# Start-up pipeline of the first product: finer a12 steps, interleaved s2 steps, split x loads, and reordered ScalarE and VectorE work

A Trainium2 kernel in raw Bass, reviewed for correctness before it was run.

## The reference

~~~python
import math
import jax, jax.numpy as jnp
from jax import lax
import numpy as np
D_MODEL = 1024
BATCH = 1
SEQ = 1024
DEPTH = 1
N_MIXERS = 4
EPS = 1e-6
LN_EPS = 1e-5
CHUNK = 128
D_FF = 4 * D_MODEL
GM_WIDTH = 2 * D_MODEL
GM_GROUPS = 8
GM_GDIM = GM_WIDTH // GM_GROUPS
S5_WIDTH = D_MODEL
S5_GROUP = 16
S5_GROUPS = S5_WIDTH // S5_GROUP
S5_STATE = 64
S5_DT_MIN = 1e-3
S5_DT_MAX = 1e-1
RET_HEADS = max(4, D_MODEL // 256)
RET_DK = D_MODEL // RET_HEADS
RET_DV = 2 * RET_DK
RET_QD = RET_HEADS * RET_DK
RET_VD = RET_HEADS * RET_DV
ROPE_BASE = 10000.0
SC_WIDTH = D_MODEL
CONV_WIDTH = 3
kernel_name = "interleaved_hybrid_gmlp_s5_retnet_shortconv"
def _n_uses(m):
    return len(range(m, DEPTH, N_MIXERS))
def rms_norm(x, g):
    xf = x.astype(jnp.float32)
    y = xf * lax.rsqrt(jnp.mean(xf * xf, axis=-1, keepdims=True) + EPS)
    return (y * g.astype(jnp.float32)).astype(x.dtype)
def gmlp_mixer(h, w_in, ln_g, w_s, b_s, w_out):
    b, l, _ = h.shape
    z = jax.nn.gelu(h @ w_in)
    u, v = jnp.split(z, 2, axis=-1)
    vf = v.astype(jnp.float32)
    mu = jnp.mean(vf, axis=-1, keepdims=True)
    var = jnp.mean(jnp.square(vf - mu), axis=-1, keepdims=True)
    v = ((vf - mu) * lax.rsqrt(var + LN_EPS) * ln_g.astype(jnp.float32)).astype(h.dtype)
    v = v.reshape(b, l // CHUNK, CHUNK, GM_GROUPS, GM_GDIM)
    causal = jnp.tril(jnp.ones((CHUNK, CHUNK), dtype=bool))
    ws = jnp.where(causal[None], w_s, jnp.zeros_like(w_s))
    sv = jnp.einsum('gts,bnsge->bntge', ws, v) + b_s.T[None, None, :, :, None]
    return (u * sv.reshape(b, l, GM_WIDTH)) @ w_out
def _complex_combine(e1, e2):
    a1r, a1i, b1r, b1i = e1
    a2r, a2i, b2r, b2i = e2
    return (a2r * a1r - a2i * a1i,
            a2r * a1i + a2i * a1r,
            a2r * b1r - a2i * b1i + b2r,
            a2r * b1i + a2i * b1r + b2i)
def s5_mixer(h, w_in, log_dt, a_re, a_im, b_re, b_im, c_re, c_im, d_skip, w_glu):
    f32 = jnp.float32
    b, l, _ = h.shape
    u = (h @ w_in).astype(f32)
    dt = jnp.exp(log_dt.astype(f32))[:, None]
    ar, ai = a_re.astype(f32), a_im.astype(f32)
    mag = jnp.exp(ar * dt)
    ang = ai * dt
    abar_r, abar_i = mag * jnp.cos(ang), mag * jnp.sin(ang)
    den = ar * ar + ai * ai
    nr, ni = abar_r - 1.0, abar_i
    cr = (nr * ar + ni * ai) / den
    ci = (ni * ar - nr * ai) / den
    br, bi = b_re.astype(f32), b_im.astype(f32)
    bbar_r = cr[..., None] * br - ci[..., None] * bi
    bbar_i = cr[..., None] * bi + ci[..., None] * br
    cre, cim = c_re.astype(f32), c_im.astype(f32)
    uc = u.reshape(b, l // CHUNK, CHUNK, S5_GROUPS, S5_GROUP).transpose(1, 0, 2, 3, 4)
    def step(carry, u_chunk):
        hr0, hi0 = carry
        bu_r = jnp.einsum('gpm,bcgm->bcgp', bbar_r, u_chunk)
        bu_i = jnp.einsum('gpm,bcgm->bcgp', bbar_i, u_chunk)
        a_r = jnp.broadcast_to(abar_r, bu_r.shape)
        a_i = jnp.broadcast_to(abar_i, bu_i.shape)
        pr, pi, sr, si = lax.associative_scan(_complex_combine, (a_r, a_i, bu_r, bu_i), axis=1)
        hr = pr * hr0[:, None] - pi * hi0[:, None] + sr
        hi = pr * hi0[:, None] + pi * hr0[:, None] + si
        y = jnp.einsum('gmp,bcgp->bcgm', cre, hr) - jnp.einsum('gmp,bcgp->bcgm', cim, hi)
        return (hr[:, -1], hi[:, -1]), y
    init = (jnp.zeros((b, S5_GROUPS, S5_STATE), f32), jnp.zeros((b, S5_GROUPS, S5_STATE), f32))
    _, y = lax.scan(step, init, uc)
    y = y.transpose(1, 0, 2, 3, 4).reshape(b, l, S5_WIDTH) + d_skip.astype(f32) * u
    z = jax.nn.gelu(y).astype(h.dtype)
    val, gate = jnp.split(z @ w_glu, 2, axis=-1)
    return val * jax.nn.sigmoid(gate)
def _rotate(t, cos, sin):
    t1, t2 = jnp.split(t, 2, axis=-1)
    return jnp.concatenate([t1 * cos - t2 * sin, t1 * sin + t2 * cos], axis=-1)
def retention_mixer(h, w_in, gn_g, w_out):
    f32 = jnp.float32
    b, l, _ = h.shape
    n = l // CHUNK
    proj = h @ w_in
    q, k, v, g = jnp.split(proj, [RET_QD, 2 * RET_QD, 2 * RET_QD + RET_VD], axis=-1)
    q = q.astype(f32).reshape(b, l, RET_HEADS, RET_DK)
    k = k.astype(f32).reshape(b, l, RET_HEADS, RET_DK)
    v = v.astype(f32).reshape(b, l, RET_HEADS, RET_DV)
    pos = jnp.arange(l, dtype=f32)
    inv_freq = ROPE_BASE ** (-jnp.arange(0, RET_DK, 2, dtype=f32) / RET_DK)
    theta = pos[:, None] * inv_freq[None, :]
    cos, sin = jnp.cos(theta)[:, None, :], jnp.sin(theta)[:, None, :]
    q = _rotate(q, cos, sin)
    k = _rotate(k, cos, sin) * (RET_DK ** -0.5)
    log_g = jnp.log(1.0 - 2.0 ** (-5.0 - jnp.arange(RET_HEADS, dtype=f32)))
    idx = jnp.arange(CHUNK, dtype=f32)
    diff = idx[:, None] - idx[None, :]
    dmask = jnp.where(diff[None] >= 0, jnp.exp(jnp.maximum(diff, 0.0)[None] * log_g[:, None, None]), 0.0)
    xi = jnp.exp((idx[None, :] + 1.0) * log_g[:, None])[..., None]
    zeta = jnp.exp((CHUNK - 1.0 - idx[None, :]) * log_g[:, None])[..., None]
    chunk_decay = jnp.exp(CHUNK * log_g)[:, None, None]
    def to_chunks(t):
        return t.reshape(b, n, CHUNK, RET_HEADS, t.shape[-1]).transpose(1, 0, 3, 2, 4)
    def step(R, qkv):
        qc, kc, vc = qkv
        s = jnp.einsum('bhtd,bhsd->bhts', qc, kc) * dmask
        inner = jnp.einsum('bhts,bhsv->bhtv', s, vc)
        cross = jnp.einsum('bhtd,bhdv->bhtv', qc, R) * xi
        R_new = chunk_decay * R + jnp.einsum('bhsd,bhsv->bhdv', kc * zeta, vc)
        return R_new, inner + cross
    R0 = jnp.zeros((b, RET_HEADS, RET_DK, RET_DV), f32)
    _, o = lax.scan(step, R0, (to_chunks(q), to_chunks(k), to_chunks(v)))
    o = o.transpose(1, 0, 3, 2, 4).reshape(b, l, RET_HEADS, RET_DV)
    mu = jnp.mean(o, axis=-1, keepdims=True)
    var = jnp.mean(jnp.square(o - mu), axis=-1, keepdims=True)
    o = ((o - mu) * lax.rsqrt(var + LN_EPS)).reshape(b, l, RET_VD) * gn_g.astype(f32)
    return (jax.nn.silu(g) * o.astype(h.dtype)) @ w_out
def shortconv_mixer(h, w_in, conv_w, w_out):
    gate_b, gate_c, xin = jnp.split(h @ w_in, 3, axis=-1)
    z = gate_c * xin
    y = lax.conv_general_dilated(z, conv_w, window_strides=(1,), padding=[(CONV_WIDTH - 1, 0)],
                                 dimension_numbers=('NWC', 'WIO', 'NWC'),
                                 feature_group_count=SC_WIDTH)
    return (gate_b * y) @ w_out
def channel_mlp(h, w1, w2):
    return jnp.square(jax.nn.relu(h @ w1)) @ w2
def setup_inputs(seed: int = 0) -> dict:
    key = jax.random.key(seed)
    ks = iter(jax.random.split(key, 40))
    f32 = jnp.float32
    nA, nB, nC, nD = _n_uses(0), _n_uses(1), _n_uses(2), _n_uses(3)
    def nrm(shape, std):
        return jax.random.normal(next(ks), shape, f32) * std
    def gain(shape):
        return 1.0 + 0.02 * jax.random.normal(next(ks), shape, f32)
    x = jax.random.normal(next(ks), (BATCH, SEQ, D_MODEL), f32)
    norm1_g = gain((DEPTH, D_MODEL))
    norm2_g = gain((DEPTH, D_MODEL))
    mlp_w1 = nrm((DEPTH, D_MODEL, D_FF), D_MODEL ** -0.5)
    mlp_w2 = nrm((DEPTH, D_FF, D_MODEL), D_FF ** -0.5)
    final_g = gain((D_MODEL,))
    a_w_in = nrm((nA, D_MODEL, 2 * GM_WIDTH), D_MODEL ** -0.5)
    a_ln_g = gain((nA, GM_WIDTH))
    a_ws = nrm((nA, GM_GROUPS, CHUNK, CHUNK), CHUNK ** -0.5)
    a_bs = gain((nA, GM_GROUPS, CHUNK))
    a_w_out = nrm((nA, GM_WIDTH, D_MODEL), GM_WIDTH ** -0.5)
    b_w_in = nrm((nB, D_MODEL, S5_WIDTH), D_MODEL ** -0.5)
    b_log_dt = jax.random.uniform(next(ks), (nB, S5_GROUPS), f32,
                                  math.log(S5_DT_MIN), math.log(S5_DT_MAX))
    b_a_re = -0.5 + 0.01 * jax.random.normal(next(ks), (nB, S5_GROUPS, S5_STATE), f32)
    b_a_im = (math.pi * jnp.arange(S5_STATE, dtype=f32))[None, None, :] \
        + 0.01 * jax.random.normal(next(ks), (nB, S5_GROUPS, S5_STATE), f32)
    b_b_re = nrm((nB, S5_GROUPS, S5_STATE, S5_GROUP), (2 * S5_GROUP) ** -0.5)
    b_b_im = nrm((nB, S5_GROUPS, S5_STATE, S5_GROUP), (2 * S5_GROUP) ** -0.5)
    b_c_re = nrm((nB, S5_GROUPS, S5_GROUP, S5_STATE), (2 * S5_STATE) ** -0.5)
    b_c_im = nrm((nB, S5_GROUPS, S5_GROUP, S5_STATE), (2 * S5_STATE) ** -0.5)
    b_d = nrm((nB, S5_WIDTH), 1.0)
    b_w_glu = nrm((nB, S5_WIDTH, 2 * D_MODEL), S5_WIDTH ** -0.5)
    c_w_in = nrm((nC, D_MODEL, 2 * RET_QD + 2 * RET_VD), D_MODEL ** -0.5)
    c_gn_g = gain((nC, RET_VD))
    c_w_out = nrm((nC, RET_VD, D_MODEL), RET_VD ** -0.5)
    d_w_in = nrm((nD, D_MODEL, 3 * SC_WIDTH), D_MODEL ** -0.5)
    d_conv_w = nrm((nD, CONV_WIDTH, 1, SC_WIDTH), CONV_WIDTH ** -0.5)
    d_w_out = nrm((nD, SC_WIDTH, D_MODEL), SC_WIDTH ** -0.5)
    return {"x": x, "norm1_g": norm1_g, "norm2_g": norm2_g, "mlp_w1": mlp_w1, "mlp_w2": mlp_w2,
            "final_g": final_g,
            "a_w_in": a_w_in, "a_ln_g": a_ln_g, "a_ws": a_ws, "a_bs": a_bs, "a_w_out": a_w_out,
            "b_w_in": b_w_in, "b_log_dt": b_log_dt, "b_a_re": b_a_re, "b_a_im": b_a_im,
            "b_b_re": b_b_re, "b_b_im": b_b_im, "b_c_re": b_c_re, "b_c_im": b_c_im,
            "b_d": b_d, "b_w_glu": b_w_glu,
            "c_w_in": c_w_in, "c_gn_g": c_gn_g, "c_w_out": c_w_out,
            "d_w_in": d_w_in, "d_conv_w": d_conv_w, "d_w_out": d_w_out}
def reference(x, norm1_g, norm2_g, mlp_w1, mlp_w2, final_g,
              a_w_in, a_ln_g, a_ws, a_bs, a_w_out,
              b_w_in, b_log_dt, b_a_re, b_a_im, b_b_re, b_b_im, b_c_re, b_c_im, b_d, b_w_glu,
              c_w_in, c_gn_g, c_w_out,
              d_w_in, d_conv_w, d_w_out):
    for i in range(DEPTH):
        m, j = i % N_MIXERS, i // N_MIXERS
        hn = rms_norm(x, norm1_g[i])
        if m == 0:
            y = gmlp_mixer(hn, a_w_in[j], a_ln_g[j], a_ws[j], a_bs[j], a_w_out[j])
        elif m == 1:
            y = s5_mixer(hn, b_w_in[j], b_log_dt[j], b_a_re[j], b_a_im[j], b_b_re[j], b_b_im[j],
                         b_c_re[j], b_c_im[j], b_d[j], b_w_glu[j])
        elif m == 2:
            y = retention_mixer(hn, c_w_in[j], c_gn_g[j], c_w_out[j])
        else:
            y = shortconv_mixer(hn, d_w_in[j], d_conv_w[j], d_w_out[j])
        x = x + y.astype(x.dtype)
        x = x + channel_mlp(rms_norm(x, norm2_g[i]), mlp_w1[i], mlp_w2[i]).astype(x.dtype)
    return rms_norm(x, final_g)
_drawn_inputs = setup_inputs
def setup_inputs(seed=0):
    import zlib
    import numpy as np
    out = dict(_drawn_inputs(seed))
    spreads = {}
    factors = {'norm1_g': 3.225, 'norm2_g': 12.56, 'final_g': 7.244, 'a_ln_g': 29.432, 'a_bs': 19.6}
    for name, (base, spread) in spreads.items():
        noise = np.random.default_rng([zlib.crc32(name.encode()), seed]).standard_normal(out[name].shape)
        drawn = base * np.exp(spread * noise) if base else spread * noise
        out[name] = __import__('jax').numpy.asarray(drawn.astype(out[name].dtype))
    for name, factor in factors.items():
        out[name] = (out[name] * factor).astype(out[name].dtype)
    return out
~~~

## The kernel before

This version passed the check below.

Parts that the change does not touch are left out, as marked.

~~~python
from contextlib import ExitStack
import concourse.bass as bass
from concourse import mybir
F32 = mybir.dt.float32
F32R = mybir.dt.float32r
ALU = mybir.AluOpType
ACT = mybir.ActivationFunctionType
P = 128
T = 1024
D = 1024
W = 2 * D
F = 4 * D
GROUPS = 8
NB = 512
MT = T // P
KT = D // P
JT = W // P
BANKS = 8
QT = NB // P
EPS = 1e-6
LN_EPS = 1e-5
SINGLES = 8
DOUBLES = 3
SUMMED = [2, 3, 4, 5, 6, 7]
S_SINGLE = ["a11", "a12", "s2", "s1", "s3", "s4", "a22"]
S_DOUBLE = ["a11", "s1", "s2", "s4", "s3", "a12", "a22"]
COMBOS = ["a12", "s2", "s1", "s3", "s4", "a22"]
STEPPED = {0: ["a11", "s2", "s1"], 4: ["a11", "a12", "s2", "s1", "a22"]}
REGIONS = ["a11", "a12", "a22", "s2", "s3", "s4", "s1"]
BLOCKS = ["c11", "c22", "c12", "c21"]
CHAIN_START = {0, 1, 3}
CHAIN_START_DOUBLE = {0, 1, 5}
def kind(n):
    return "v" if n < 2 else "u" if n < 4 else "hid"
def slot(n, pos):
    return 7 * n + pos + (7 if n >= 4 else 0)
def slot_double(d, pos):
# ... lines 38 to 61 left out
RIGHT_PLACE = {0: "b11", 1: "b21", 2: "b21", 3: "b11", 4: "b12", 5: "b22", 6: "b21"}
RIGHT_PLACE_SUMS = {0: "b11", 1: "b21", 2: "b12", 3: "b21", 4: "b11", 5: "b22", 6: "b21"}
SUM_OF = {2: "t2", 3: "t1", 4: "t3", 6: "t4"}
# ... lines 65 to 67 left out
def trunk(nc, x, norm1_g, norm2_g, mlp_w1, mlp_w2, final_g, a_w_in, a_ln_g, a_ws, a_bs, a_w_out, out):
# ... lines 69 to 75 left out
    with ExitStack() as ctx:
        def at(name, shape, offset, dt=F32):
            return nc.alloc_sbuf_tensor_at(name, shape, dt, offset=offset)
        def sem(name):
            return ctx.enter_context(nc.semaphore(name))
        BASE = 4224
        REGION = 16384
        HALF = 8192
# ... lines 84 to 169 left out
        ps = ctx.enter_context(nc.psum_tensor("banks", [P, BANKS, NB], F32))
        sums_dram = nc.dram_tensor("sums", [len(SUMMED), 7, P, QT * NB], F32).ap()
        v_dram = nc.dram_tensor("v_blocks", [2, 4, P, QT * NB], F32).ap()
        scale_dram = nc.dram_tensor("row_scales", [MT, P], F32).ap()
        t_dram = nc.dram_tensor("right_sums", [4, P, QT * NB], F32).ap()
        y_dram = nc.dram_tensor("y_blocks", [4, NB, NB], F32).ap()
# ... lines 176 to 190 left out
            kb = 1 - kb
            c = D * (n - 4) + NB * fb
            return w1_fours[:, kb, :, c:c + NB]
        def weight_double(d, h, b):
            kb, fb = int(b[1]) - 1, int(b[2]) - 1
            source, first = (w_out_v, 8 * h) if d == 0 else (w2_v, 16 * (d - 1) + 8 * h)
            return source[:, first + 4 * kb:first + 4 * kb + 4, NB * fb:NB * (fb + 1)]
        def summed_of(d, h):
            return (2, 4, 6)[d] + h
        x_landed = {b: sem(f"x_landed_{b}") for b in ("a11_left", "a11_right", "a12", "a21", "a22")}
        quarter_landed = [sem(f"quarter_landed{i}") for i in range(4)]
        pair_landed = {(b, h): sem(f"pair_landed_{b}_{h}") for b in ("b11", "b12", "b22") for h in range(2)}
        left3_landed = sem("left3_landed")
        rows_landed = {b: sem(f"rows_landed_{b}") for b in BLOCKS}
        spare_landed = sem("spare_landed")
        v12_landed = sem("v12_landed")
        g1_landed = sem("g1_landed")
        gains_landed = sem("gains_landed")
        ws_landed = sem("ws_landed")
        bias_landed = sem("bias_landed")
        final_landed = sem("final_landed")
        g2_landed = sem("g2_landed")
        quads_landed = {b: sem(f"quads_landed_{b}") for b in ("a11", "a21", "a12", "a22")}
        pool_quads_landed = {b: sem(f"pool_quads_landed_{b}") for b in ("a21", "a12", "a22")}
        y_turned = sem("y_turned")
        y_scaled = sem("y_scaled")
# ... lines 217 to 226 left out
        low_done = sem("low_done")
        combo_high = sem("combo_high")
        first_rounded = sem("first_rounded")
        combo_low = sem("combo_low")
# ... lines 231 to 275 left out
        def left_buffer(d, half):
            turn = half + (14 if d == 2 else 0)
            return turn % 3
        def left_index(d, half):
            b = left_buffer(d, half)
# ... lines 281 to 295 left out
        Y_FINAL = {"c12": 3, "c22": 4, "c11": 5, "c21": 6}
# ... lines 297 to 307 left out
        def filled(eng, what, bank):
            eng.wait_ge(full[bank], fill[what, bank] + 1)
        def emptied(eng, what, bank):
            eng.wait_ge(drained[bank], fill[what, bank] + 1)
        def y_final(eng, blk):
            for bank in set_of(slot_double(0, Y_FINAL[blk])):
                emptied(eng, ("double", 0, Y_FINAL[blk]), bank)
        def combo_count(n, s, k=3):
            before = ["a11"] + COMBOS
            before = sum(4 if b in STEPPED[n] else 1 for b in before[:before.index(s)])
            return (16 if n == 4 else 0) + before + (k if s in STEPPED[n] else 0) + 1
        def high_count(n, s, k=3):
            return combo_count(n, s, k) - 1
        def combo_sum_count(n, s, k=3):
            if n == 0:
                return {"s2": k + 1, "s1": 5, "s4": 6}[s]
            return {"s3": 6 + k + 1, "s2": 10 + k + 1, "s1": 14 + k + 1, "s4": 18 + k + 1}[s]
        def u_scaled_count(n, blk):
            return 3 * (n - 2) + BLOCKS.index(blk) + 1
        block = ctx.enter_context(nc.Block())
        @block.tensor
        def _(pe):
            def begin_fill(what, bank):
                fill[what, bank] = fills[bank]
                if fills[bank]:
                    pe.wait_ge(drained[bank], fills[bank])
                fills[bank] += 1
            def products(bank, stat_high, stat_low, mov_high, mov_low, start, stop, begins):
# ... lines 336 to 345 left out
            def single_unit(n, pos, k):
                s = S_SINGLE[pos]
                if n in (0, 4):
                    if s in STEPPED[n]:
                        pe.wait_ge(combo_low, combo_count(n, s, k))
                    elif k == 0:
                        pe.wait_ge(combo_low, combo_count(n, s))
                pe.wait_ge(low_done, unit(n, pos, k) + 1)
                e = k % 4
                for m in range(4):
# ... lines 356 to 361 left out
                    if kind(n) == "v":
                        products(bank, high[s][:, k, c], low[s][:, k, c], ring_high[e][:, :], ring_low[e][:, :],
                                 start, stop, m == 0)
                    else:
                        products(bank, ring_high[e][:, c], ring_low[e][:, c], high[s][:, k, :], low[s][:, k, :],
                                 start, stop, m == 0)
            def first_unit():
                banks = set_of(slot(0, 0))
                rows_high, rows_low = high["a11"][:, 0, :], low["a11"][:, 0, :]
                pe.wait_ge(first_rounded, 1)
                pe.wait_ge(high_done, unit(0, 0, 0) + 1)
                for m in range(4):
                    begin_fill(("product", 0, 0), banks[m])
                    c = slice(m * P, (m + 1) * P)
                    mm = nc.tensor.matmul(ps[:, banks[m], :], rows_high[:, c], walked(ring_high[0][:, :]), start=True,
                                          stop=False, skip_group_check=True)
                    if m == 0:
                        mm.then_inc(unit_begun, 1)
                pe.wait_ge(combo_low, 1)
                for m in range(4):
                    c = slice(m * P, (m + 1) * P)
                    nc.tensor.matmul(ps[:, banks[m], :], rows_low[:, c], walked(ring_high[0][:, :]), start=False,
                                     stop=False, skip_group_check=True)
                pe.wait_ge(low_done, unit(0, 0, 0) + 1)
                for m in range(4):
                    c = slice(m * P, (m + 1) * P)
                    nc.tensor.matmul(ps[:, banks[m], :], rows_high[:, c], walked(ring_low[0][:, :]), start=False,
                                     stop=False, skip_group_check=True)
            def double_unit(d, pos, k):
                pe.wait_ge(low_done, unit_double(d, pos, k) + 1)
                e = (k + 2) % 4
                left, right = (0, 1) if left_first(d, pos, k) else (1, 0)
# ... lines 394 to 401 left out
            def last_units():
                for m in range(4):
                    bank = set_of(slot_double(2, 6))[m]
                    c = slice(m * P, (m + 1) * P)
                    for k in range(4, 8):
                        if m == 0:
                            pe.wait_ge(low_done, unit_double(2, 6, k) + 1)
                        e = pair_entry(2, 6, k)
                        left, right = (0, 1) if left_first(2, 6, k) else (1, 0)
                        products(bank, pair_high[e][:, left, c], pair_low[e][:, left, c],
                                 pair_high[e][:, right, :], pair_low[e][:, right, :], False, k == 7, m == 0)
            def mini(n, blk):
                held = rows[:, 4:8, 0:NB] if blk == "c12" else spare
                banks = chain_set(n) if blk == "c21" else other_set(n)
                fb = int(blk[2]) - 1
                pe.wait_ge(normed, norm_count(n, blk, 3))
                for m in range(4):
                    begin_fill(("mini", n, blk), banks[m])
# ... lines 420 to 423 left out
                    mm.then_inc(full[banks[m]], 1)
            def warm(count):
                for _ in range(count):
                    nc.tensor.matmul(ps[:, 0, 0:P], ident[:, :], ident[:, :], start=True, stop=True)
            def turn_g1():
                pe.wait_ge(g1_landed, 16)
                begin_fill("g1", 7)
                nc.tensor.transpose(ps[:, 7, 0:KT], g1_rows[:, :], ident[0:KT, 0:KT]).then_inc(full[7], 1)
            def turn_gains():
                pe.wait_ge(gains_landed, 16)
                bank = other_set(1)[1]
                begin_fill("gains", bank)
                nc.tensor.transpose(ps[:, bank, 0:JT], gain_rows[:, :], ident[0:JT, 0:JT]).then_inc(full[bank], 1)
            def first_turn(k):
                pe.wait_ge(x_landed["a11_left" if k < 2 else "a11_right"], 16)
                begin_fill(("turn", 0, "a11"), 4 + k)
                for c in range(4):
                    tr = nc.tensor.transpose(ps[:, 4 + k, c * P:(c + 1) * P], rows[:, c, k * P:(k + 1) * P],
                                             ident[:, :])
                tr.then_inc(full[4 + k], 1)
            def turn(blk, banks):
                tb, kb = int(blk[1]) - 1, int(blk[2]) - 1
                pe.wait_ge(x_landed[blk], 16)
                for k in range(4):
                    begin_fill(("turn", 0, blk), banks[k])
                    f = (4 * kb + k) * P
                    for c in range(4):
# ... lines 451 to 453 left out
            def turn_ws():
                pe.wait_ge(ws_masked, 1)
                for i in range(2):
                    bank = other_set(1)[2 + i]
# ... lines 458 to 461 left out
            def single(n):
                for pos in range(7):
                    for k in range(4):
# ... lines 465 to 468 left out
                        if n == 0 and pos == 0 and k == 0:
                            first_turn(2)
                            first_turn(3)
                        if n == 0 and pos == 0 and k > 0:
                            turn({1: "a12", 2: "a21", 3: "a22"}[k], set_of(1))
                        if pos == 2 and k == 2 and n == 1:
                            turn_gains()
                            turn_ws()
                        if pos == 4 and k == 1 and kind(n) == "u":
                            if n == 2:
                                for bank in other_set(1)[2:4]:
                                    emptied(pe, "ws", bank)
                            mini(n, "c11")
                        if pos == 0 and k == 2 and n == 3:
# ... lines 483 to 487 left out
            def double(d):
                for pos in range(7):
                    for k in range(4 if (d, pos) == (2, 6) else 8):
                        double_unit(d, pos, k)
                        if d == 0 and pos == 0 and k == 3:
                            mini(3, "c21")
            pe.wait_ge(ident_done, 1)
            warm(4)
            turn_g1()
            warm(2)
            first_turn(0)
            first_turn(1)
            warm(2)
            for n in range(4):
                single(n)
            double(0)
            for n in range(4, 8):
                single(n)
            double(1)
            double(2)
            last_units()
        @block.sync
        def _(sp):
# ... lines 511 to 671 left out
            def double(d):
# ... lines 673 to 757 left out
                if d == 0:
                    y_final(sp, "c22")
                    move_quads(sp, "a21", "c22", quad_a21, (0, 1))
                left(13)
                if d == 1:
                    left_freed(2, 1)
                    load_left(2, 1)
                if d == 0:
# ... lines 766 to 777 left out
                    sp.wait_ge(low_done, unit_double(0, 6, 7) + 1)
                    move_quads(sp, "a22", "c21", quad_a22, (0, 1))
                    sp.wait_ge(quads_landed["a22"], 128)
                    sp.wait_ge(pool_quads_landed["a22"], 128)
                    sp.wait_ge(low_done, unit(4, 0, 3) + 1)
                    load_sum("t3", "b11")
                    sp.dma_start(y_of("c21"), block_of["c21"]).then_inc(y_stored["c21"], 16)
            def load_x(blk, t, f, width):
                sp.dma_start(rows[:, t:t + 4, f:f + width], x_v[:, t:t + 4, f:f + width]).then_inc(x_landed[blk], 16)
            load_x("a11_left", 0, 0, NB // 2)
            sp.dma_start(quarter[0][:, 0:1, :], weight(0, "b11")[:, 0:1, :]).then_inc(first_landed, 16)
            load_x("a11_right", 0, NB // 2, NB // 2)
            sp.dma_start(quarter[0][:, 1:2, :], weight(0, "b11")[:, 1:2, :]).then_inc(second_landed, 16)
            load(("b11", 0), quarter[0][:, 2:4, :], weight(0, "b11")[:, 2:4, :], quarter_landed[0], "quarter0")
            load_x("a12", 0, NB, NB)
            load_x("a21", 4, 0, NB)
            load_weight(0, "b21")
            load_x("a22", 4, NB, NB)
            load_weight(0, "b12")
            sp.wait_ge(*landed["b21", 0])
            load_weight(0, "b22")
            sp.dma_start(ws_nat[:, :, :], ws_v).then_inc(ws_landed, 16)
            sp.dma_start(bias[:, :, :].rearrange("p g t -> p (g t)"),
                         a_bs.rearrange("a g t -> a (g t)").to_broadcast([P, GROUPS * P])).then_inc(bias_landed, 16)
# ... lines 802 to 819 left out
        def _(act):
# ... lines 821 to 851 left out
            def split_pair_high(d, pos, k):
# ... lines 853 to 875 left out
                else:
                    before = (d, pos - 1) if pos else (d - 1, 6)
                    filled(act, ("double", *before), set_of(slot_double(*before))[3])
                nc.scalar.activation(pair_high[pair_entry(d, pos, k)][:, :, :], pair_of(d, pos, k), ACT.Copy)\
                  .then_inc(high_done, 1)
            def next_high(n, k):
# ... lines 882 to 885 left out
            def evict_turned(blk, banks, steps=range(4)):
                dst = {"a11": raw_a11, "a12": raw_a12, "a21": raw_a21, "a22": raw_a22}[blk]
                kb = int(blk[2]) - 1
                for k in steps:
                    f = 4 * kb + k
                    filled(act, ("turn", 0, blk), banks[k])
                    if blk == "a11":
                        act.wait_ge(combo_low, k + 1)
                    nc.scalar.activation(dst[:, k, :], ps[:, banks[k], :], ACT.Copy, scale=g1[:, f:f + 1])\
                      .then_inc(drained[banks[k]], 1)
            def first_high(k):
                filled(act, ("turn", 0, "a11"), 4 + k)
                nc.scalar.activation(high["a11"][:, k, :], ps[:, 4 + k, :], ACT.Copy, scale=g1[:, k:k + 1])\
                  .then_inc(combo_high, 1)
            def scale_a11(steps):
                act.wait_ge(g2_landed, 16)
                for k in steps:
                    act.wait_ge(y_turned, k + 1)
                    nc.scalar.activation(raw_a11[:, k, :], raw_a11[:, k, :], ACT.Copy,
                                         scale=g2_fours[:, 1, k:k + 1]).then_inc(y_scaled, 1)
            def high_a11():
                for k in range(4):
                    act.wait_ge(y_scaled, k + 1)
                    nc.scalar.activation(high["a11"][:, k, :], raw_a11[:, k, :], ACT.Copy).then_inc(combo_high, 1)
            def high_turned(s, steps=range(4)):
                if s == "a12":
                    act.wait_ge(unit_begun, done(unit_double(0, 6, 5)))
                for k in steps:
                    act.wait_ge(y_turned, {"a12": 8, "a22": 12}[s] + k + 1)
                    nc.scalar.activation(high[s][:, k, :], raw_of[s][:, k, :], ACT.Copy,
                                         scale=g2_fours[:, 0, k:k + 1]).then_inc(combo_high, 1)
            def high_step(n, s, k):
                act.wait_ge(combo_sum, combo_sum_count(n, s, k))
                nc.scalar.activation(high[s][:, k, :], raw_of[s][:, k, :], ACT.Copy).then_inc(combo_high, 1)
            def high_combo(n, s):
                if s in ("a12", "a22"):
                    for bank in set_of(1):
                        emptied(act, ("turn", 0, s), bank)
                else:
                    act.wait_ge(combo_sum, combo_sum_count(n, "s1" if (n, s) == (0, "s3") else s))
                nc.scalar.activation(high[s][:, :, :], raw_of[s][:, :, :], ACT.Copy).then_inc(combo_high, 1)
            def snap(n, i):
                pos, blk = [(0, "c11"), (2, "c12"), (3, "c22")][i]
                banks = set_of(slot(n, pos))
                if n in (1, 2):
                    act.wait_ge(v_stored[blk], 16 * n)
                    act.wait_ge(ln_counted, block_piece(n - 1, blk, 3))
# ... lines 933 to 937 left out
                for m in range(4):
                    filled(act, ("product", n, pos), banks[m])
                    nc.scalar.activation(halves(block_of[blk][:, m, :]), result(banks[m]), ACT.Copy,
                                         scale=-1.0 if n >= 4 and blk == "c12" else 1.0)\
                      .then_inc(drained[banks[m]], 1)
            def finished(n, blk, m):
                pos = {"c11": 1, "c22": 4, "c12": 5, "c21": 6}[blk]
                bank = set_of(slot(n, pos))[m]
                if blk == "c21":
                    filled(act, ("product", n, pos), bank)
                    return result(bank)
                emptied(act, ("product", n, pos), bank)
                return halves(block_of[blk][:, m, :])
            def activate(n, blk):
# ... lines 952 to 968 left out
                if kind(n) == "u":
                    for m in range(4):
                        if blk == "c21":
                            emptied(act, ("product", n, 6), banks[m])
                        else:
                            act.wait_ge(u_scaled, u_scaled_count(n, blk))
# ... lines 975 to 981 left out
                for m in range(4):
                    if blk == "c21":
                        emptied(act, ("product", n, 6), banks[m])
                    else:
                        act.wait_ge(relued, relu_count(n, blk, m))
# ... lines 987 to 996 left out
            def square_rows(d, blk, sums, signal, steps=range(4)):
                tb, fb = int(blk[1]) - 1, int(blk[2]) - 1
                pos = Y_FINAL[blk]
                if blk == "c12":
                    act.wait_ge(sum_stored["s3"], 32 if d == 0 else 16 * len(SUMMED))
                for m in steps:
                    emptied(act, ("double", d, pos), set_of(slot_double(d, pos))[m])
                    nc.scalar.activation(spare[:, m, :], block_of[blk][:, m, :], ACT.Square,
                                         accum_out=sums[:, fb, 4 * tb + m:4 * tb + m + 1]).then_inc(signal, 1)
            def single(n):
                if n == 0:
                    evict_turned("a12", set_of(1))
                    high_combo(0, "a12")
                    split_high(0, 1, 0)
                    split_high(0, 1, 1)
                    square_x((0, 1, 2, 3), 0, NB)
                    split_high(0, 1, 2)
                    split_high(0, 1, 3)
                    evict_turned("a22", set_of(1))
                    act.wait_ge(x_squared, 4)
                    snap(0, 0)
                elif n == 4:
                    for k in range(4):
                        split_high(4, 1, k)
                    snap(4, 0)
                    high_step(4, "s2", 0)
                    split_high(4, 2, 0)
                    high_step(4, "s2", 1)
                    split_high(4, 2, 1)
                    split_high(4, 2, 2)
                    high_step(4, "s2", 2)
                    split_high(4, 2, 3)
                    high_step(4, "s2", 3)
                    split_high(4, 3, 0)
                    high_step(4, "s1", 0)
                    split_high(4, 3, 1)
                    high_step(4, "s1", 1)
                    split_high(4, 3, 2)
                    snap(4, 1)
                    high_step(4, "s1", 2)
                    high_step(4, "s1", 3)
                    split_high(4, 3, 3)
                    high_combo(4, "s3")
                    split_high(4, 4, 0)
                    split_high(4, 4, 1)
# ... lines 1042 to 1044 left out
                        normalise(n - 1, "c21")
                        split_high(n, 1, 0)
                        activate(n - 1, "c21")
                    else:
                        activate(n - 1, "c21")
                        split_high(n, 1, 0)
                    for k in range(1, 4):
                        split_high(n, 1, k)
                if n == 0:
                    for k in range(4):
                        high_step(0, "s2", k)
                if n != 4:
                    split_high(n, 2, 0)
                    split_high(n, 2, 1)
                    if n == 0:
                        square_x((0, 1, 2, 3), NB, D)
                    else:
                        snap(n, 0)
                    split_high(n, 2, 2)
                    split_high(n, 2, 3)
                    if n == 2:
                        act.wait_ge(ln_step, MT + 1)
                        nc.scalar.activation(ln_std[:, :], ln_ve[:, :], ACT.Sqrt).then_inc(ln_rooted, 1)
                    split_high(n, 3, 0)
                if n == 0:
                    act.wait_ge(x_squared, 8)
                    high_step(0, "s1", 0)
                    high_step(0, "s1", 1)
                    split_high(0, 3, 1)
                    high_step(0, "s1", 2)
                    high_step(0, "s1", 3)
                    high_combo(0, "s3")
                    split_high(0, 3, 2)
                    square_x((4, 5), 0, D)
                    square_x((6, 7), 0, D)
                    snap(0, 1)
                    act.wait_ge(x_summed, 1)
# ... lines 1082 to 1175 left out
            nc.scalar.activation(table_load[:, :], ident[:, 0:1], ACT.Sqrt)
            def square_x(steps, first, end):
                for m in steps:
                    if (m, first) in ((0, NB), (4, 0)):
                        act.wait_ge(x_landed["a12" if m == 0 else "a21"], 16)
                    if m == 4:
                        act.wait_ge(x_landed["a22"], 16)
                    half = first // NB
                    if m < 4:
# ... lines 1185 to 1189 left out
                        if m > 5:
                            act.wait_ge(x_squared, m + 3)
                    nc.scalar.activation((junk if m < 4 else junk_low)[:, blocks, :], rows[:, m, first:end].rearrange("p (b f) -> p b f", f=NB),
                                         ACT.Square, accum_out=x_sq[:, half, m:m + 1]).then_inc(x_squared, 1)
            act.wait_ge(eps_set, 1)
            split_high(0, 0, 0)
            emptied(act, "g1", 7)
            first_high(1)
            split_high(0, 0, 1)
            split_high(0, 0, 2)
            first_high(2)
            split_high(0, 0, 3)
            first_high(3)
            evict_turned("a11", set_of(1))
            for n in range(4):
                single(n)
            double(0)
            for n in range(4, 8):
                single(n)
            double(1)
            double(2)
            def finish_b(m):
                act.wait_ge(o_multiplied, m + 1)
                act.wait_ge(o_step, 3 if m < 4 else m)
                nc.scalar.activation(rows[:, m, NB:], rows[:, m, NB:], ACT.Copy, scale=o_rstd[:, m:m + 1])\
                  .then_inc(o_done_b, 1)
            for m in range(4):
# ... lines 1217 to 1226 left out
        def _(dve):
            def s3_rows(k):
                filled(dve, ("turn", 0, "a21"), 4 + k)
                emptied(dve, ("turn", 0, "a11"), 4 + k)
                dve.wait_ge(gains_negated, 1)
                nc.vector.scalar_tensor_tensor(out=raw_s3[:, k, :], in0=ps[:, 4 + k, :], scalar=neg_g1[:, k:k + 1],
                                               in1=raw_a11[:, k, :], op0=ALU.mult, op1=ALU.add)\
                  .then_inc(drained[4 + k], 1)
            def scale_u(n, blk):
                pos, half = {"c11": 1, "c22": 4, "c12": 5}[blk], int(blk[1]) - 1
                for bank in set_of(slot(n, pos)):
                    emptied(dve, ("product", n, pos), bank)
                dve.wait_ge(scales_landed, 16)
                nc.vector.tensor_tensor(block_of[blk], block_of[blk],
# ... lines 1241 to 1290 left out
            def sum_t_double(d, i, h):
# ... lines 1292 to 1308 left out
                nc.vector.tensor_tensor(*args, ALU.subtract).then_inc(t_summed, 1)
            def first_low(k):
                if k == 0:
                    dve.wait_ge(first_rounded, 1)
                else:
                    dve.wait_ge(combo_high, k)
                nc.vector.scalar_tensor_tensor(out=low["a11"][:, k, :], in0=ps[:, 4 + k, :], scalar=g1[:, k:k + 1],
                                               in1=high["a11"][:, k, :].bitcast(F32), op0=ALU.mult, op1=ALU.subtract)\
                  .then_inc(combo_low, 1)
            def low_a11(n, k):
                dve.wait_ge(combo_high, high_count(n, "a11", k))
                nc.vector.tensor_tensor(low["a11"][:, k, :], raw_a11[:, k, :], high["a11"][:, k, :].bitcast(F32),
                                        ALU.subtract).then_inc(combo_low, 1)
            def low_turned(s, steps=range(4)):
                for k in steps:
                    dve.wait_ge(combo_high, high_count(4, s, k))
                    nc.vector.scalar_tensor_tensor(out=low[s][:, k, :], in0=raw_of[s][:, k, :],
                                                   scalar=g2_fours[:, 0, k:k + 1],
                                                   in1=high[s][:, k, :].bitcast(F32), op0=ALU.mult, op1=ALU.subtract)\
                      .then_inc(combo_low, 1)
            def low_step(n, s, k):
                dve.wait_ge(combo_high, high_count(n, s, k))
                nc.vector.tensor_tensor(low[s][:, k, :], raw_of[s][:, k, :], high[s][:, k, :].bitcast(F32),
                                        ALU.subtract).then_inc(combo_low, 1)
            def low_combo(n, s):
                dve.wait_ge(combo_high, high_count(n, s))
                nc.vector.tensor_tensor(low[s][:, :, :], raw_of[s][:, :, :], high[s][:, :, :].bitcast(F32),
                                        ALU.subtract).then_inc(combo_low, 1)
            def turn_y(blk, steps=range(4)):
# ... lines 1338 to 1343 left out
                for j in steps:
                    nc.vector.transpose(dst[:, j, :], src[:, :, j:P:4]).then_inc(y_turned, 1)
            def s2_step(k):
                emptied(dve, ("turn", 0, "a22"), set_of(1)[k])
                emptied(dve, ("turn", 0, "a21"), set_of(1)[k])
# ... lines 1349 to 1388 left out
            ADD_TO = ["c11", "c22", "c12", "c12", "c22", "c11", "c21"]
# ... lines 1390 to 1488 left out
            def turned_products():
# ... lines 1490 to 1499 left out
                split_low(4, 1, 3)
                low_step(4, "s2", 0)
                turn_y("a22", [1])
                sum_turned("s2", [1])
                split_low(4, 2, 0)
                low_step(4, "s2", 1)
                turn_y("a22", [2])
                sum_turned("s2", [2])
                split_low(4, 2, 1)
                split_low(4, 2, 2)
                low_step(4, "s2", 2)
                turn_y("a22", [3])
                sum_turned("s2", [3])
                split_low(4, 2, 3)
                low_step(4, "s2", 3)
                sum_s1(0)
                split_low(4, 3, 0)
                add_block(4, "c11", [0])
                low_step(4, "s1", 0)
                add_block(4, "c11", [1, 2, 3])
                sum_s1(1)
                split_low(4, 3, 1)
                low_step(4, "s1", 1)
                sum_s1(2)
                sum_s1(3)
                low_step(4, "s1", 2)
                split_low(4, 3, 2)
                low_step(4, "s1", 3)
                split_low(4, 3, 3)
            def single(n):
                prev = n - 1 if n not in (0, 4) else -1
                summed = prev in SUMMED
                if n == 0:
                    low_combo(0, "a12")
                    for k in range(4):
                        s3_rows(k)
                    split_low(0, 1, 0)
                    split_low(0, 1, 1)
                    split_low(0, 1, 2)
                    for k in range(4):
                        s2_step(k)
                    split_low(0, 1, 3)
                    sum_t(0, 0)
                elif n == 4:
                    turned_products()
                else:
                    split_low(n, 1, 0)
                    sum_t(n, 0)
                    split_low(n, 1, 1)
                    if kind(prev) == "u":
                        gate(prev, "c21")
                    split_low(n, 1, 2)
                    split_low(n, 1, 3)
                if n != 4:
                    sum_t(n, 1)
                    if n == 0:
                        low_step(0, "s2", 0)
                    split_low(n, 2, 0)
                    if n == 0:
                        low_step(0, "s2", 1)
                    if summed:
                        sum_s(prev, 0)
                    split_low(n, 2, 1)
                    if n == 0:
                        low_step(0, "s2", 2)
                        low_step(0, "s2", 3)
                        sum_combo(0, "s1")
                    if summed:
                        sum_s(prev, 1)
                    split_low(n, 2, 2)
                    if summed:
                        sum_s(prev, 2)
                    split_low(n, 2, 3)
                if n in (1, 2):
# ... lines 1574 to 1586 left out
                if n != 4:
                    add_block(n, "c11")
                    split_low(n, 3, 0)
                    if n == 0:
                        low_step(0, "s1", 0)
                        low_step(0, "s1", 1)
                    if kind(n) == "u":
                        scale_u(n, "c11")
                    split_low(n, 3, 1)
                if n == 0:
                    low_step(0, "s1", 2)
                    low_step(0, "s1", 3)
                    low_combo(0, "s3")
                    split_low(0, 3, 2)
                    sum_t(0, 2)
# ... lines 1602 to 1695 left out
            def double(d):
# ... lines 1697 to 1734 left out
                for pos in range(1, 7):
# ... lines 1736 to 1778 left out
                    for k in range(4):
# ... lines 1780 to 1786 left out
                        if pos < 6 or d == 1:
# ... lines 1788 to 1797 left out
                            if (d, pos, k) == (0, 5, 1):
                                turn_y("a21", [1])
                        elif d == 0:
                            split_low(3, 7, k)
# ... lines 1802 to 1815 left out
            nc.vector.tensor_copy(gains[:, 0:KT], ps[:, 7, 0:KT]).then_inc(drained[7], 1)
            emptied(dve, "g1", 7)
            filled(dve, ("turn", 0, "a11"), 4)
            nc.vector.tensor_scalar(high["a11"][:, 0, :], ps[:, 4, :], g1[:, 0:1], None, ALU.mult)\
              .then_inc(first_rounded, 1)
            first_low(0)
            split_low(0, 0, 0)
            first_low(1)
            split_low(0, 0, 1)
            split_low(0, 0, 2)
            first_low(2)
            split_low(0, 0, 3)
            first_low(3)
            for n in range(4):
                single(n)
            double(0)
            for n in range(4, 8):
                single(n)
            double(1)
            double(2)
            finish_a(1)
            finish_a(2)
# ... lines 1838 to 1887 left out
_INS = ["x", "norm1_g", "norm2_g", "mlp_w1", "mlp_w2", "final_g", "a_w_in", "a_ln_g", "a_ws", "a_bs", "a_w_out"]
def kernel(**inputs):
# ... lines 1890 to 1895 left out
    for name in _INS:
        a = _np.ascontiguousarray(inputs[name])
        arrays[f"in_{name}_dram"] = a
        args.append(nc.dram_tensor(f"in_{name}_dram", a.shape, _mybir.dt.from_np(a.dtype), kind="ExternalInput").ap())
    args.append(nc.dram_tensor("out_0_dram", (1, T, D), F32, kind="ExternalOutput").ap())
# ... lines 1901 to 1904 left out
~~~

## The change

The change shortens the start of the first Strassen-style product by letting work begin on smaller pieces. The first quadrant of x arrives in a 128-column load, a second 128-column load and a 256-column load, and the second transpose moves inside the first matmul unit. The a12 operand is rounded and split in four steps, so the TensorE can start each a12 unit when its own slice is ready. The s2 steps, the squares of x and the ring splits are interleaved on ScalarE and VectorE to match, and the combo counters are renumbered.

~~~diff
--- before.py
+++ after.py
@@ -24,9 +24,9 @@
 SUMMED = [2, 3, 4, 5, 6, 7]
 S_SINGLE = ["a11", "a12", "s2", "s1", "s3", "s4", "a22"]
 S_DOUBLE = ["a11", "s1", "s2", "s4", "s3", "a12", "a22"]
 COMBOS = ["a12", "s2", "s1", "s3", "s4", "a22"]
-STEPPED = {0: ["a11", "s2", "s1"], 4: ["a11", "a12", "s2", "s1", "a22"]}
+STEPPED = {0: ["a11", "a12", "s2", "s1"], 4: ["a11", "a12", "s2", "s1", "a22"]}
 REGIONS = ["a11", "a12", "a22", "s2", "s3", "s4", "s1"]
 BLOCKS = ["c11", "c22", "c12", "c21"]
 CHAIN_START = {0, 1, 3}
 CHAIN_START_DOUBLE = {0, 1, 5}
@@ -196,9 +196,9 @@
             source, first = (w_out_v, 8 * h) if d == 0 else (w2_v, 16 * (d - 1) + 8 * h)
             return source[:, first + 4 * kb:first + 4 * kb + 4, NB * fb:NB * (fb + 1)]
         def summed_of(d, h):
             return (2, 4, 6)[d] + h
-        x_landed = {b: sem(f"x_landed_{b}") for b in ("a11_left", "a11_right", "a12", "a21", "a22")}
+        x_landed = {b: sem(f"x_landed_{b}") for b in ("a11_first", "a11_second", "a11_right", "a12", "a21", "a22")}
         quarter_landed = [sem(f"quarter_landed{i}") for i in range(4)]
         pair_landed = {(b, h): sem(f"pair_landed_{b}_{h}") for b in ("b11", "b12", "b22") for h in range(2)}
         left3_landed = sem("left3_landed")
         rows_landed = {b: sem(f"rows_landed_{b}") for b in BLOCKS}
@@ -314,9 +314,9 @@
                 emptied(eng, ("double", 0, Y_FINAL[blk]), bank)
         def combo_count(n, s, k=3):
             before = ["a11"] + COMBOS
             before = sum(4 if b in STEPPED[n] else 1 for b in before[:before.index(s)])
-            return (16 if n == 4 else 0) + before + (k if s in STEPPED[n] else 0) + 1
+            return (19 if n == 4 else 0) + before + (k if s in STEPPED[n] else 0) + 1
         def high_count(n, s, k=3):
             return combo_count(n, s, k) - 1
         def combo_sum_count(n, s, k=3):
             if n == 0:
@@ -376,8 +376,9 @@
                     mm = nc.tensor.matmul(ps[:, banks[m], :], rows_high[:, c], walked(ring_high[0][:, :]), start=True,
                                           stop=False, skip_group_check=True)
                     if m == 0:
                         mm.then_inc(unit_begun, 1)
+                first_turn(1)
                 pe.wait_ge(combo_low, 1)
                 for m in range(4):
                     c = slice(m * P, (m + 1) * P)
                     nc.tensor.matmul(ps[:, banks[m], :], rows_low[:, c], walked(ring_high[0][:, :]), start=False,
@@ -434,9 +435,9 @@
                 bank = other_set(1)[1]
                 begin_fill("gains", bank)
                 nc.tensor.transpose(ps[:, bank, 0:JT], gain_rows[:, :], ident[0:JT, 0:JT]).then_inc(full[bank], 1)
             def first_turn(k):
-                pe.wait_ge(x_landed["a11_left" if k < 2 else "a11_right"], 16)
+                pe.wait_ge(x_landed[["a11_first", "a11_second", "a11_right", "a11_right"][k]], 16)
                 begin_fill(("turn", 0, "a11"), 4 + k)
                 for c in range(4):
                     tr = nc.tensor.transpose(ps[:, 4 + k, c * P:(c + 1) * P], rows[:, c, k * P:(k + 1) * P],
                                              ident[:, :])
@@ -495,10 +496,9 @@
             warm(4)
             turn_g1()
             warm(2)
             first_turn(0)
-            first_turn(1)
-            warm(2)
+            warm(3)
             for n in range(4):
                 single(n)
             double(0)
             for n in range(4, 8):
@@ -783,14 +783,15 @@
                     load_sum("t3", "b11")
                     sp.dma_start(y_of("c21"), block_of["c21"]).then_inc(y_stored["c21"], 16)
             def load_x(blk, t, f, width):
                 sp.dma_start(rows[:, t:t + 4, f:f + width], x_v[:, t:t + 4, f:f + width]).then_inc(x_landed[blk], 16)
-            load_x("a11_left", 0, 0, NB // 2)
+            load_x("a11_first", 0, 0, P)
             sp.dma_start(quarter[0][:, 0:1, :], weight(0, "b11")[:, 0:1, :]).then_inc(first_landed, 16)
-            load_x("a11_right", 0, NB // 2, NB // 2)
+            load_x("a11_second", 0, P, P)
             sp.dma_start(quarter[0][:, 1:2, :], weight(0, "b11")[:, 1:2, :]).then_inc(second_landed, 16)
+            load_x("a11_right", 0, 2 * P, 2 * P)
+            load_x("a12", 0, NB, NB)
             load(("b11", 0), quarter[0][:, 2:4, :], weight(0, "b11")[:, 2:4, :], quarter_landed[0], "quarter0")
-            load_x("a12", 0, NB, NB)
             load_x("a21", 4, 0, NB)
             load_weight(0, "b21")
             load_x("a22", 4, NB, NB)
             load_weight(0, "b12")
@@ -917,11 +918,11 @@
             def high_step(n, s, k):
                 act.wait_ge(combo_sum, combo_sum_count(n, s, k))
                 nc.scalar.activation(high[s][:, k, :], raw_of[s][:, k, :], ACT.Copy).then_inc(combo_high, 1)
             def high_combo(n, s):
-                if s in ("a12", "a22"):
+                if s == "a22":
                     for bank in set_of(1):
-                        emptied(act, ("turn", 0, s), bank)
+                        emptied(act, ("turn", 0, "a22"), bank)
                 else:
                     act.wait_ge(combo_sum, combo_sum_count(n, "s1" if (n, s) == (0, "s3") else s))
                 nc.scalar.activation(high[s][:, :, :], raw_of[s][:, :, :], ACT.Copy).then_inc(combo_high, 1)
             def snap(n, i):
@@ -1005,15 +1006,18 @@
                                          accum_out=sums[:, fb, 4 * tb + m:4 * tb + m + 1]).then_inc(signal, 1)
             def single(n):
                 if n == 0:
                     evict_turned("a12", set_of(1))
-                    high_combo(0, "a12")
+                    for k in range(4):
+                        emptied(act, ("turn", 0, "a12"), set_of(1)[k])
+                        nc.scalar.activation(high["a12"][:, k, :], raw_a12[:, k, :], ACT.Copy).then_inc(combo_high, 1)
                     split_high(0, 1, 0)
                     split_high(0, 1, 1)
-                    square_x((0, 1, 2, 3), 0, NB)
                     split_high(0, 1, 2)
+                    square_x((0,), 0, NB)
                     split_high(0, 1, 3)
                     evict_turned("a22", set_of(1))
+                    square_x((1, 2, 3), 0, NB)
                     act.wait_ge(x_squared, 4)
                     snap(0, 0)
                 elif n == 4:
                     for k in range(4):
@@ -1050,13 +1054,17 @@
                         split_high(n, 1, 0)
                     for k in range(1, 4):
                         split_high(n, 1, k)
                 if n == 0:
-                    for k in range(4):
-                        high_step(0, "s2", k)
+                    high_step(0, "s2", 0)
+                    high_step(0, "s2", 1)
                 if n != 4:
                     split_high(n, 2, 0)
+                    if n == 0:
+                        high_step(0, "s2", 2)
                     split_high(n, 2, 1)
+                    if n == 0:
+                        high_step(0, "s2", 3)
                     if n == 0:
                         square_x((0, 1, 2, 3), NB, D)
                     else:
                         snap(n, 0)
@@ -1195,13 +1203,13 @@
             split_high(0, 0, 0)
             emptied(act, "g1", 7)
             first_high(1)
             split_high(0, 0, 1)
-            split_high(0, 0, 2)
             first_high(2)
-            split_high(0, 0, 3)
             first_high(3)
             evict_turned("a11", set_of(1))
+            split_high(0, 0, 2)
+            split_high(0, 0, 3)
             for n in range(4):
                 single(n)
             double(0)
             for n in range(4, 8):
@@ -1529,16 +1537,21 @@
             def single(n):
                 prev = n - 1 if n not in (0, 4) else -1
                 summed = prev in SUMMED
                 if n == 0:
-                    low_combo(0, "a12")
-                    for k in range(4):
-                        s3_rows(k)
+                    low_step(0, "a12", 0)
+                    s3_rows(0)
+                    low_step(0, "a12", 1)
+                    s3_rows(1)
+                    low_step(0, "a12", 2)
+                    s3_rows(2)
                     split_low(0, 1, 0)
+                    s3_rows(3)
+                    low_step(0, "a12", 3)
                     split_low(0, 1, 1)
                     split_low(0, 1, 2)
-                    for k in range(4):
-                        s2_step(k)
+                    s2_step(0)
+                    s2_step(1)
                     split_low(0, 1, 3)
                     sum_t(0, 0)
                 elif n == 4:
                     turned_products()
@@ -1555,13 +1568,15 @@
                     if n == 0:
                         low_step(0, "s2", 0)
                     split_low(n, 2, 0)
                     if n == 0:
+                        s2_step(2)
                         low_step(0, "s2", 1)
                     if summed:
                         sum_s(prev, 0)
                     split_low(n, 2, 1)
                     if n == 0:
+                        s2_step(3)
                         low_step(0, "s2", 2)
                         low_step(0, "s2", 3)
                         sum_combo(0, "s1")
                     if summed:
@@ -1821,12 +1836,12 @@
             first_low(0)
             split_low(0, 0, 0)
             first_low(1)
             split_low(0, 0, 1)
+            first_low(2)
+            first_low(3)
             split_low(0, 0, 2)
-            first_low(2)
             split_low(0, 0, 3)
-            first_low(3)
             for n in range(4):
                 single(n)
             double(0)
             for n in range(4, 8):
~~~

## The check

The check is the build for the chip, then a run in the instruction-level simulator with its race detector on. The run must end, and the outputs must be finite and agree with the reference within bounds. The ways it can end:

A. it passes
B. a data race: two accesses to the same memory (SBUF, PSUM or DRAM) that nothing orders, a PSUM bank conflict among them
C. a semaphore race: a wait that different increments can meet, or an increment or clear that is not ordered with a wait and can change what the wait sees
D. deadlock or hang: instructions wait on each other for ever, whether the build finds the cycle, the simulator stops, or the run times out
E. NaN or inf turns up in an output or on the way
F. wrong values: finite, but they differ from the reference by more than the check allows
G. a read of memory that was never written or still holds another tile's data, or an access out of bounds
H. the build refuses the kernel: no space, an operand or instruction that the hardware rules do not allow, or a check of the builder such as low-precision accumulation
I. the chip stops the program with an error

## The review, before the run

**Combo counters.** With `"a12"` in `STEPPED[0]`, the n=0 sizes are a11 4, a12 4, s2 4, s1 4, s3 1, s4 1, a22 1. The sum is 19, which matches `19 if n == 4`.
- `combo_low` on VectorE: `first_low` gives 1–4, a12 gives 5–8, s2 gives 9–12, then s1. The program order agrees: a12 step 3 precedes every s2 `low_step`.
- `combo_high` on ScalarE: `first_high(1..3)` gives 1–3, a12 gives 4–7, s2 gives 8–11. `high_count(0, "a12", k)` is 4+k, which is correct.
- After n=0 the totals are 19 low and 18 high. The first n=4 waits ask for 20 and 19, which is correct.
- `combo_sum` still goes s2 1–4, s1 5, s4 6.

**Start of the pipeline.**
- TensorE turns block 0 into bank 4, then waits for `first_rounded` and `high_done` 1. It issues four matmuls and turns block 1 into bank 5.
- It then waits for `combo_low` 1, which needs only VectorE's `first_low(0)`.
- ScalarE's `first_high(1)` needs the bank 5 turn, which of ScalarE's roundings needs only `split_high(0, 0, 0)`, already done.
- `evict_turned("a11")` now precedes `split_high(0, 0, 2)`, and its last step waits for `combo_low` 4. VectorE's `first_low(2)` and `first_low(3)` were moved ahead of `split_low(0, 0, 2)`, so there is no cycle.
- PSUM reads of banks 4–7 stay ordered: `first_high(k)`, then `first_low(k)` through `combo_high`, then the eviction through `combo_low`. Block 0 is rounded on VectorE.

**Turns of a12, a21 and a22 in banks 4–7.**
- Each `begin_fill` waits for the previous drain: a11 and a12 by ScalarE, a21 by `s3_rows`, a22 by ScalarE.
- `s3_rows(3)` now sits behind `split_low(0, 1, 0)`. That needs `split_high(0, 1, 0)`, which needs the b21 load, the a12 turn and its eviction on ScalarE, and unit (0,0,1) to have begun, none of it behind the a22 turn, so the a22 turn is still reachable.
- `evict_turned("a22")` follows `split_high(0, 1, 3)` exactly as before.

**a12 steps.** Each high step waits `emptied(act, ("turn", 0, "a12"), set_of(1)[k])`, ordering the same-engine read of `raw_a12`. `low_step` waits on `combo_high`, and the TensorE reads only slice k of a12 in unit k.

**s2 interleaving.**
- `high_step(0, "s2", 2)` needs `s2_step(2)`, behind `split_low(0, 2, 0)`, behind `split_high(0, 2, 0)`. ScalarE issues that split before the high step.
- Step 3 has the same shape around `split_high(0, 2, 1)`.
- `sum_combo(0, "s1")` follows `low_step(0, "s2", 3)`, whose wait passes through ScalarE's wait on `combo_sum` 4. All of `raw_s2` is therefore complete.

**x loads.** The columns 0–127, 128–255 and 256–511 cover the quadrant without overlap. `first_turn` picks the matching semaphore for each k. The squares of columns 0–511 inherit the ordering through `full` of banks 4–7. One more semaphore is used.

**Squares of x.** `square_x((1, 2, 3), 0, NB)` now follows the a22 eviction, so that drain no longer implies these squares are finished.
- The danger would be `junk` sharing bytes with `raw_a22` or `raw_s2`.
- The old order had no `x_squared` wait before the eviction, so an overlap with `raw_a22` would already have been an unordered pair of writes.
- `raw_s2` must survive the second-half squares, so sharing with it is unlikely if both halves use the same four blocks.
- `act.wait_ge(x_squared, 4)` still stands before `snap(0, 0)`, so the row block is not overwritten early. The counts still rise in the order 0, 1, 2, 3.

**Numerics.** The arithmetic of every operand is unchanged; only order and granularity move. Transposes inside the open accumulation groups go to other banks.

**Least trust.** The moved squares deserve the least trust, because the allocation of `junk` is not shown. Next comes any literal combo count, or use of `"a11_left"`, in lines that are not shown.

A 0.86, B 0.05, C 0.02, D 0.02, E 0.005, F 0.015, G 0.01, H 0.015, I 0.005

Forecast: A.

## The result

The version passed the check. It also gave the right result on a Trainium2 chip.

## An earlier try

An earlier version of this change deadlocked:

~~~text
DeadlockException: Deadlock detected!
simulate(): machine quiescent with 9 timeline(s) still parked — deadlock:
  core 0 I-10797: parked on SemWait { wait: SyncWait { sync_type: semaphore, id: 179, ant_name: Some("t_summed"), wait_mode: sem_ge_imm, wait_value: Some(4), wait_reg: None }, receive_overhead_ns: 35 }
  core 0 I-10798: parked on DeviceAcquire { device: Engine { engine: Pool, component: WAIT_STAGE }, role: OTHER, parts: DeviceParts { mask: 65535, mode: 0 } }
  core 0 I-351: parked on SemWait { wait: SyncWait { sync_type: semaphore, id: 174, ant_name: Some("low_done"), wait_mode: sem_ge_imm, wait_value: Some(9), wait_reg: None }, receive_overhead_ns: 12 }
  core 0 I-5878: parked on SemWait { wait: SyncWait { sync_type: semaphore, id: 174, ant_name: Some("low_done"), wait_mode: sem_ge_imm, wait_value: Some(16), wait_reg: None }, receive_overhead_ns: 0 }
  core 0 I-6450: parked on SemWait { wait: SyncWait { sync_type: semaphore, id: 178, ant_name: Some("combo_sum"), wait_mode: sem_ge_imm, wait_value: Some(3), wait_reg: None }, receive_overhead_ns: 8 }
[cut]
~~~

From that version to this one:

~~~diff
--- before.py
+++ after.py
@@ -1049,23 +1049,27 @@
                         normalise(n - 1, "c21")
                         split_high(n, 1, 0)
                         activate(n - 1, "c21")
                     else:
                         activate(n - 1, "c21")
                         split_high(n, 1, 0)
                     for k in range(1, 4):
                         split_high(n, 1, k)
                 if n == 0:
-                    for k in range(4):
-                        high_step(0, "s2", k)
+                    high_step(0, "s2", 0)
+                    high_step(0, "s2", 1)
                 if n != 4:
                     split_high(n, 2, 0)
+                    if n == 0:
+                        high_step(0, "s2", 2)
                     split_high(n, 2, 1)
+                    if n == 0:
+                        high_step(0, "s2", 3)
                     if n == 0:
                         square_x((0, 1, 2, 3), NB, D)
                     else:
                         snap(n, 0)
                     split_high(n, 2, 2)
                     split_high(n, 2, 3)
                     if n == 2:
                         act.wait_ge(ln_step, MT + 1)
                         nc.scalar.activation(ln_std[:, :], ln_ve[:, :], ACT.Sqrt).then_inc(ln_rooted, 1)
~~~

## Which parts matter

Each of these was run through the same check:

- the change without its part at lines 921 to 1059 (from `if s in ("a12", "a22"):`) of the kernel before: deadlocked ("DeadlockException: Deadlock detected! / simulate(): machine quiescent with 34 timeline(s) still parked — deadlock: /   core 0 I-10794: parked on SemWait { wait: SyncWait { sync_type: semaphore, id: 179, ant_name: Some("t_summed"), wait_mode: sem_ge_imm, wait_value: Some(4), wait_reg: None }, receive_overhead_ns: 35 }")

## Why

**The s2 handshake.** This is the place the runs decide.
- In the final ScalarE order, `high_step(0, "s2", 0)` and `high_step(0, "s2", 1)` come first. Then come `split_high(0, 2, 0)`, step 2, `split_high(0, 2, 1)` and step 3.
- The VectorE order is `s2_step(0)`, `s2_step(1)`, later `split_low(0, 2, 0)`, `s2_step(2)`, `split_low(0, 2, 1)`, `s2_step(3)`.
- Each sum that ScalarE waits for therefore stands behind a split whose high half ScalarE has already issued.

In the earlier try, ScalarE ran all four s2 steps before `split_high(0, 2, 0)`, while VectorE had the order above.
- ScalarE's third step waited for `s2_step(2)`. VectorE had that behind `split_low(0, 2, 0)`, which needs `split_high(0, 2, 0)`, still behind the waiting step.
- The dump fits. `combo_sum` is awaited at 3, which is `combo_sum_count(0, "s2", 2)`.
- `low_done` is awaited at 9. That is the value for the first unit of position 2, since two positions of four units come before it.
- The only difference to this version is the interleaving of steps 2 and 3. VectorE's own wait is not in the printed part of the dump, and the body of `split_low` is left out, so its need of the high half is inferred.

**The a12 counts.**
- ScalarE now raises `combo_high` four times for a12, from 3 to 7, and VectorE's steps wait for 4, 5, 6 and 7.
- The run without lines 921 to 1059 put back one `high_combo(0, "a12")`, so the count stops at 4.
- VectorE's `low_step(0, "a12", 1)` stands before every `s2_step`, and it waits for 5. ScalarE's next `combo_high` increment is `high_step(0, "s2", 0)`, which waits for `s2_step(0)`.
- That run deadlocked. It also put back the old s2 order, and the only line printed is a `t_summed` wait, so naming the a12 count as its first cause rests on counting.

**Totals.** For n=0, `combo_low` now ends at 4+4+4+4+1+1+1 = 19, and `combo_high` at 18. `19 if n == 4` starts n=4 at 20 and 19. With 16 left in place, the first n=4 waits would be met by n=0's increments and operands could be read before they were ready (not run).

**The a11 eviction.**
- ScalarE now runs `evict_turned("a11", set_of(1))` before `split_high(0, 0, 2)`, and each step waits `act.wait_ge(combo_low, k + 1)`.
- VectorE runs `first_low(2)` and `first_low(3)` before `split_low(0, 0, 2)`.
- Had VectorE kept its old order, eviction step 2 would wait for `first_low(2)`. That would stand behind a split whose high half followed the eviction, which is a cycle (not run).

**The second transpose.** `first_turn(1)` inside `first_unit` needs `first_rounded`, `high_done` 1 and `a11_second`, all available before bank 5 is filled. It writes bank 5. By the Trainium skill's page "PSUM — Partial Sum Buffer", a clear of the written bits covers only the bank written, so the open groups in other banks keep theirs. With the `a11_first` semaphore for k=1, columns 128 to 255 could be read before they land (not run).

**a12 on ScalarE.** `emptied(act, ("turn", 0, "a12"), set_of(1)[k])` makes each rounding wait for the eviction that wrote `raw_a12`.

**Not settled.** Where `junk` lies is left out. The pass says the moved squares harm nothing in this version, but not by how wide a margin. The value of the separate parts was not isolated.

## On a chip

A simulator pass alone leaves the real timing of engines and DMAs open. Here the result states that the version also gave the right output on a Trainium2 chip, with nothing shown on how many runs were made.

## The review in hindsight

The forecast was right. The step that decided it was: "`high_step(0, "s2", 2)` needs `s2_step(2)`, behind `split_low(0, 2, 0)`, behind `split_high(0, 2, 0)`. ScalarE issues that split before the high step." That is exactly the order whose absence deadlocked the earlier try. The counts of 19 and 18, and the four a12 increments, were also worked out correctly.

One step, on the moved squares, rests on a premise that the review did not state: "an overlap with `raw_a22` would already have been an unordered pair of writes". Both writes are on ScalarE, so the step needs the check to treat two writes of one engine with no semaphore between them as unordered. No tool message shows this, but the code fits it: `square_x` has ScalarE wait for its own earlier squares with `act.wait_ge(x_squared, m + 3)`. If the check took program order as enough, this step alone would not exclude an overlap.

The place of least trust was given to `junk`, whose allocation is left out. The runs show instead that the two-engine s2 interleaving is a place where a small difference in order deadlocks.

## What to carry to other kernels

When one engine's steps are interleaved with another's, write both orders side by side. Check that no item one engine waits for stands behind work that needs, directly or through a third engine, something the waiting engine issues later. The earlier try deadlocked although only two steps stood too early.

When one operation is divided into several, recount every increment against every wait on that semaphore, including the base offset of later phases. Move producer and consumer together, since the run that put back one engine's part of this change deadlocked.
